# A change to a kernel

A Trainium2 kernel in Tile. Each change is traced through the code before it is run; then its result is given, and at the end why.

## The inputs

From the reference program:

~~~python
D_MODEL = 2048
BATCH = 1
SEQ = 512
DEPTH = 1
GRID_W = 64
MIX_WIDTH = D_MODEL
MLA_HEADS = 8
MLA_NOPE = 128
MLA_ROPE = 64
MLA_V = 128
MLA_Q_RANK = 512
MLA_KV_RANK = 256
ROPE_THETA = 10000.0
NA_HEADS = 8
NA_HEAD_DIM = 128
NA_ROWS_MAX = 8
NA_COLS = 16
D_FF = 4 * D_MODEL
Q_BLOCK = 128
NORM_EPS = 1e-6
MLA_WIDTH = MLA_HEADS * MLA_V
NA_WIDTH = NA_HEADS * NA_HEAD_DIM
MLA_QK = MLA_NOPE + MLA_ROPE
IN_COLS = MLA_Q_RANK + MLA_KV_RANK + MLA_ROPE + 3 * NA_WIDTH
kernel_name = "hybrid_mla_natten_sqrelu_block"
_drawn_inputs = setup_inputs
def setup_inputs(seed: int = 0) -> dict:
    key = jax.random.key(seed)
    ks = jax.random.split(key, 20)
    f32 = jnp.float32
    def nrm(k, shape, scale):
        return jax.random.normal(k, shape, f32) * scale
    def gain(k, n):
        return 1.0 + 0.02 * jax.random.normal(k, (DEPTH, n), f32)
    return {
        "x": jax.random.normal(ks[0], (BATCH, SEQ, D_MODEL), f32),
        "attn_norm_g": gain(ks[1], D_MODEL),
        "w_in": nrm(ks[2], (DEPTH, D_MODEL, IN_COLS), D_MODEL ** -0.5),
        "q_norm_g": gain(ks[3], MLA_Q_RANK),
        "w_uq": nrm(ks[4], (DEPTH, MLA_Q_RANK, MLA_HEADS * MLA_QK), MLA_Q_RANK ** -0.5),
        "kv_norm_g": gain(ks[5], MLA_KV_RANK),
        "w_ukv": nrm(ks[6], (DEPTH, MLA_KV_RANK, MLA_HEADS * (MLA_NOPE + MLA_V)), MLA_KV_RANK ** -0.5),
        "na_rpb": nrm(ks[7], (DEPTH, NA_HEADS, 2 * NA_ROWS_MAX - 1, 2 * NA_COLS - 1), 0.5),
        "mla_out_norm_g": gain(ks[8], MLA_WIDTH),
        "na_out_norm_g": gain(ks[9], NA_WIDTH),
        "w_out": nrm(ks[10], (DEPTH, MIX_WIDTH, D_MODEL), MIX_WIDTH ** -0.5),
        "mlp_norm_g": gain(ks[11], D_MODEL),
        "w_ff1": nrm(ks[12], (DEPTH, D_MODEL, D_FF), D_MODEL ** -0.5),
        "w_ff2": nrm(ks[13], (DEPTH, D_FF, D_MODEL), (1.5 * D_FF) ** -0.5),
        "final_norm_g": 1.0 + 0.02 * jax.random.normal(ks[14], (D_MODEL,), f32),
    }
def setup_inputs(seed=0):
    import zlib
    import numpy as np
    out = dict(_drawn_inputs(seed))
    spreads = {}
    factors = {'q_norm_g': 5.861,
     'kv_norm_g': 3.314,
     'mla_out_norm_g': 5.713,
     'na_out_norm_g': 5.424,
     'mlp_norm_g': 4.31,
     'final_norm_g': 2.8}
    for name, (base, spread) in spreads.items():
        noise = np.random.default_rng([zlib.crc32(name.encode()), seed]).standard_normal(out[name].shape)
        drawn = base * np.exp(spread * noise) if base else spread * noise
        out[name] = __import__('jax').numpy.asarray(drawn.astype(out[name].dtype))
    for name, factor in factors.items():
        out[name] = (out[name] * factor).astype(out[name].dtype)
    return out
~~~

## The kernel

This version passes the check below. Parts that the changes do not touch are left out, as marked.

~~~python
from contextlib import ExitStack
import numpy as np
import concourse.bass as bass
import concourse.tile as tile
from concourse import mybir
from concourse.masks import make_identity
from concourse._compat import with_exitstack
F32 = mybir.dt.float32
F32R = mybir.dt.float32r
AF = mybir.ActivationFunctionType
ALU = mybir.AluOpType
AX = mybir.AxisListType
PSUM = bass.MemoryType.PSUM
P = 128
D = 2048
S = 512
NM = S // P
DFF = 8192
QR, KVR, RP = 512, 256, 64
NCC = QR + KVR + RP
H = 8
QK = 192
EPS = 1e-6
MLA_SCALE = QK ** -0.5
NA_SCALE = 128 ** -0.5
UNIT = 1024
CH = [512] + [1024] * 7 + [512]
NSP = 3
G_MLP, G_Q, G_KV, G_A, G_N, G_IN, G_END = 0, 16, 20, 22, 30, 38, 54
@with_exitstack
def block_kernel(ctx, tc, x, xT, w_c, w_ckv, w_qkv, w_uqn, w_uqr, w_ukv, rpb, gcols, w_out, w_ff1, w_ff2, w_ff2s, g_fin,
                 cs, mask, out):
    nc = tc.nc
    KD = D // P
    stacks = {}
    def open_pool(name, bufs=1, **kw):
        e = ExitStack()
        p = e.enter_context(tc.tile_pool(name=name, bufs=bufs, **kw))
        stacks[name] = e
        return p
    def close_pool(name):
        stacks.pop(name).close()
    const = open_pool("const", side="left")
    wp = open_pool("wp", side="left")
    ps_mm = open_pool("ps_mm", space=PSUM)
    ps_ax = open_pool("ps_ax", space=PSUM)
    def mmt(name):
        return ps_mm.tile([P, 512], F32, name=name, tag="mm", bufs=4)
    def sct(name):
        return ps_ax.tile([P, 512], F32, name=name, tag="sc", bufs=2)
    def trt(name):
        return ps_ax.tile([P, 512], F32, name=name, tag="tr", bufs=1)
    def pvt(name):
        return ps_ax.tile([P, 512], F32, name=name, tag="pv", bufs=1)
    def raw_unit(src, name):
        n = src.shape[-1]
        raw = wp.tile([P, UNIT], F32, name=name + "r", tag="raw", bufs=3)
        nc.sync.dma_start(out=raw[:, :n], in_=src)
        return raw[:, :n]
    def unit_bufs(name):
        return [wp.tile([P, UNIT], F32R, name=f"{name}{t}", tag=t, bufs=4) for t in ("hi", "lo")]
    def unit(src, k, name):
        raw = raw_unit(src, name)
        n = src.shape[-1]
        u = [t[:, :n] for t in unit_bufs(name)]
        split(u[0], u[1], raw)
        return [t.rearrange("p (k n) -> p k n", k=k) for t in u]
    def split(hi, lo, src, scale=None):
        if scale is None:
            i = nc.scalar.copy(hi, src)
            nc.vector.tensor_tensor(out=lo, in0=src, in1=hi.bitcast(F32), op=ALU.subtract)
        else:
            i = nc.scalar.activation(hi, src, AF.Copy, scale=scale)
            nc.vector.scalar_tensor_tensor(out=lo, in0=src, scalar=scale, in1=hi.bitcast(F32),
                                           op0=ALU.mult, op1=ALU.subtract)
        return i
    def mm3(ps, a, b, first, last):
        (ah, al), (bh, bl) = a, b
        nc.tensor.matmul(ps, ah, bh, start=first, stop=False)
        nc.tensor.matmul(ps, ah, bl, start=False, stop=False)
        nc.tensor.matmul(ps, al, bh, start=False, stop=last)
    def scaled_copy(i, dst, src, scale):
        if i % 2 == 0:
            nc.scalar.activation(dst, src, AF.Copy, scale=scale)
        else:
            nc.vector.tensor_scalar(out=dst, in0=src, scalar1=scale, scalar2=None, op0=ALU.mult)
    def pair(u, k, cs_):
        return tuple(t[:, k, cs_] for t in u)
    ident = const.tile([P, P], F32, name="ident")
    make_identity(nc, ident)
    nhalf = const.tile([P, 4], F32, name="nhalf")
    nc.gpsimd.memset(nhalf, -0.5)
    ones = const.tile([P, P], F32, name="ones")
    nc.gpsimd.memset(ones, 1.0)
    gc = const.tile([P, G_END], F32, name="gc")
    nc.scalar.dma_start(out=gc, in_=gcols)
    css = const.tile([P, 2, NM, RP // 2], F32, name="css")
    stat = const.tile([P, 96], F32, name="stat")
    def rstd(dst, ss, n, cnt):
        nc.vector.tensor_scalar(out=dst, in0=ss, scalar1=1.0 / n, scalar2=EPS, op0=ALU.mult, op1=ALU.add)
        nc.gpsimd.tensor_tensor(out=dst, in0=dst, in1=nhalf[:, :cnt], op=ALU.pow)
    HR = RP // 2
    KH = KD // 2
    SQ_, RQ_, SX, RX, SP, SS_ = 8, 12, 40, 4, 64, 68
    hpool = open_pool("hpool", side="right")
    AT = [[hpool.tile([P, 3, 256], F32R, name=f"AT{k}_{j}") for j in range(2)] for k in range(KH)]
    AS = [[hpool.tile([P, 4, 256], F32R, name=f"AS{k}_{j}") for j in range(2)] for k in range(KH)]
    lat = open_pool("lat", side="right")
    cn = lat.tile([P, NM, QR], F32, name="cn")
    ckn = lat.tile([P, NM, KVR + RP], F32, name="ckn")
    krd = lat.tile([P, NM, 2, RP], F32, name="krd")
    jk = lat.tile([P, QR], F32, name="jk")
    ln = open_pool("ln", side="left")
    SO = (2, 3, 0, 1)
    def lnt(name, tag, w, bufs, dt=F32):
        return ln.tile([P, w], dt, name=name, tag=tag, bufs=bufs)
    def a21t(k):
        return [lnt(f"a21_{k}_{j}", f"a21{j}", 256, 2, F32R) for j in range(2)]
    rB = ln.tile([P, S], F32, name="rB")
    ab = ln.tile([P, S], F32, name="ab")
    a21_0 = a21t(0)
    xn0 = lnt("xn0", "xn", 1024, 1)
    def load_xT(k):
        t = ln.tile([P, 4, 256], F32, name=f"xt{k}", tag="xt", bufs=4)
        for j in range(2 if k == 0 else 1):
            w = 2 if k == 0 else 4
            nc.sync.dma_start(out=t[:, j * w:(j + 1) * w], in_=xT[k].rearrange("p (b n) -> p b n", b=4)[:, j * w:(j + 1) * w])
        return t
    xt0 = load_xT(0)
    x0 = xt0[:, :2].rearrange("p b n -> p (b n)")
    nc.vector.scalar_tensor_tensor(out=ab, in0=x0, scalar=-1.0, in1=x0, op0=ALU.mult, op1=ALU.max)
    rc = mmt("rc")
    for m in range(NM):
        nc.tensor.matmul(rc[:, m:m + 1], ab[:, SO[m] * P:(SO[m] + 1) * P], ones[:, :1], start=True, stop=True)
    sg, sc_ = stat[:, SS_:SS_ + NM], stat[:, SP:SP + NM]
    nc.vector.tensor_scalar(out=sg, in0=rc[:, :NM], scalar1=1.0 / P, scalar2=1e-3, op0=ALU.mult, op1=ALU.add)
    nc.vector.reciprocal(out=sc_, in_=sg)
    def spread(name, col, order, ab):
        ps = mmt(name)
        nc.vector.tensor_tensor(out=ab.rearrange("p (m n) -> p m n", m=NM), in0=ident.unsqueeze(1).broadcast_to([P, NM, P]),
                                in1=stat[:, col:col + NM].unsqueeze(2).broadcast_to([P, NM, P]), op=ALU.mult)
        for h in range(2):
            o = order[2 * h]
            nc.tensor.matmul(ps[:, h * 256:(h + 1) * 256], ones, ab[:, o * P:o * P + 256], start=True, stop=True)
        return ps
    rt_ = spread("rbt", SP, SO, ab)
    rB3 = rB.rearrange("p (b n) -> p b n", b=2)
    pcs = [mmt(f"pc{m}") for m in range(NM)]
    pks = [(sct, sct, trt, pvt)[m](f"pk{m}")[:, :KVR + RP] for m in range(NM)]
    def TT(out, a, b, op):
        nc.vector.tensor_tensor(out=out, in0=a, in1=b, op=op)
    def sums(k, xt):
        a21, a11, a22, a12 = (xt[:, b] for b in range(4))
        TT(a22, a21, a22, ALU.add)
        TT(a21, a11, a21, ALU.subtract)
        TT(a11, a22, a11, ALU.subtract)
        TT(a12, a12, a11, ALU.subtract)
        split(AS[k][0], AS[k][1], xt)
    pend = None
    for k in range(KH):
        xt = load_xT(k) if k else xt0
        for j in range(2):
            sc = nc.vector.scalar_tensor_tensor(out=xt[:, 2 * j:2 * j + 2], in0=xt[:, 2 * j:2 * j + 2],
                                                scalar=gc[:, G_IN + k + KH * j:G_IN + k + KH * j + 1],
                                                in1=rB3 if k else rt_.rearrange("p (b n) -> p b n", b=2), op0=ALU.mult, op1=ALU.mult)
        a21 = a21t(k) if k else a21_0
        if k == 0:
            with tc.issue_after(sc.ins):
                u = unit(w_c[k, 0], 2, f"wc{k}")
                u2 = unit(w_ckv[k, 0], 2, f"wk{k}")
            sa = split(AT[k][0], AT[k][1], xt[:, 1:4])
            split(a21[0], a21[1], xt[:, 0])
            with tc.issue_after(sa.ins):
                nc.scalar.copy(rB, rt_)
        else:
            with tc.issue_after(sa.ins):
                u = unit(w_c[k, 0], 2, f"wc{k}")
                u2 = unit(w_ckv[k, 0], 2, f"wk{k}")
            split(AT[k][0], AT[k][1], xt[:, 1:4])
            split(a21[0], a21[1], xt[:, 0])
# ... lines 181 to 183 left out
        for c in ((), (0,), (1,), (2,), (3,), (4,), (5,), (6, 7))[k]:
            xn = lnt(f"xn{c}", "xn", 1024, 1) if c else xn0
            nc.sync.dma_start(out=xn, in_=x[(c // 2) * P:(c // 2 + 1) * P, (c % 2) * 1024:(c % 2 + 1) * 1024])
            with tc.issue_after(sa.ins):
                nc.scalar.activation(xn, xn, AF.Square, accum_out=stat[:, SX + c:SX + c + 1])
        for j in range(2):
            for m in range(NM):
                ms = slice(m % 2 * P, (m % 2 + 1) * P)
                if j == 0 and m > 1:
                    a = tuple(t[:, ms] for t in a21)
                else:
                    a = tuple(t[:, (2 - m // 2 if j else 0), ms] for t in AT[k])
                st, sp_ = k == 0 and j == 0, k == KH - 1 and j == 1
                mm3(pcs[m], a, pair(u, j, slice(0, QR)), st, sp_)
                mm3(pks[m], a, pair(u2, j, slice(0, KVR + RP)), st, sp_)
    sums(*pend)
    nc.scalar.dma_start(out=css, in_=cs)
# ... lines 201 to 206 left out
        scaled_copy(m, cn[:, m], pcs[m], stat[:, RX + m:RX + m + 1])
    for m in range(NM):
        scaled_copy(m + 1, ckn[:, m], pks[m], stat[:, RX + m:RX + m + 1])
    close_pool("ln")
    rt_ = spread("rhot", RX, (0, 1, 2, 3), jk)
    n_d = tc.dram_tile([P * H, S], F32, name="n_d")
    a_d = tc.dram_tile([P * H, S], F32, name="a_d")
    g_d = tc.dram_tile([8, H, 47, 8], F32, name="g_d")
    b_d = tc.dram_tile([P, H, 256], F32, name="b_d")
    cq_d = tc.dram_tile([P, NM, QR], F32, name="cq_d")
    ckv_d = tc.dram_tile([P, NM, KVR], F32, name="ckv_d")
    kr_d = tc.dram_tile([P, NM, 2 * RP], F32, name="kr_d")
    q_d, k_d, v_d = ([tc.dram_tile([P, 1024], F32, name=f"{t}_d{p}") for p in range(4)] for t in "qkv")
    for qr in range(8):
        nc.gpsimd.dma_start(out=g_d[qr], in_=rpb[:, :, 7 - qr:15 - qr])
    for ql in range(16):
        nc.gpsimd.dma_start(out=b_d[ql * 8:(ql + 1) * 8],
                            in_=g_d[:, :, 15 - ql:47 - ql, :].rearrange("q h c r -> q h (c r)"))
    def opB(nm, src):
        u = unit_bufs(nm)
        split(u[0], u[1], src)
        return [t.rearrange("p (k n) -> p k n", k=8) for t in u]
    now, tasks = [0], []
    def hook():
        now[0] += 1
        while tasks and tasks[0][0] <= now[0]:
            tasks.pop(0)[2]()
    def at(due, fn):
        tasks.append((due, len(tasks), fn))
        tasks.sort(key=lambda t: t[:2])
    def strassen_t(nm, getA, b, m1, tile, v, t2):
        def prod(ps, a, bop, first):
            for kk in range(8):
                ah, al = getA(a, kk)
                bh, bl = (t[:, kk] for t in bop)
                kw = dict(skip_group_check=True)
                nc.tensor.matmul(ps, bh, ah, start=first and kk == 0, stop=False, **kw)
                nc.tensor.matmul(ps, bh, al, start=False, stop=False, **kw)
                nc.tensor.matmul(ps, bl, ah, start=False, stop=kk == 7, **kw)
            hook()
        b11, b21, b12, b22 = b
        PX, PY, PZ = mmt(f"px{nm}")[:, :256], mmt(f"py{nm}")[:, :256], mmt(f"pz{nm}")[:, :256]
        prod(PX, "a11", opB(f"ob11{nm}", b11), True)
        u2, z5 = tile("u2", 256), tile("z5", 256)
        nc.scalar.copy(m1, PX)
        prod(PY, "a12", opB(f"ob21{nm}", b21), True)
        TT(b11, b12, b11, ALU.subtract)
        TT(t2, b22, b11, ALU.subtract)
        prod(PX, "s2", opB(f"ot2{nm}", t2), False)
        TT(v[0][:, :256], PY, m1, ALU.add)
        nc.scalar.copy(u2, PX)
        prod(PZ, "s1", opB(f"ot1{nm}", b11), True)
        nc.scalar.copy(z5, PZ)
        TT(b12, b22, b12, ALU.subtract)
        prod(PX, "s3", opB(f"ot3{nm}", b12), False)
        TT(v[1][:, 256:], PX, z5, ALU.add)
        prod(PZ, "s4", opB(f"ob22{nm}", b22), False)
        TT(v[1][:, :256], PZ, u2, ALU.add)
        TT(t2, b21, t2, ALU.subtract)
        prod(PX, "a22", opB(f"ot4{nm}", t2), False)
        return PX
    nap = open_pool("nap", side="left")
    rho = nap.tile([P, S], F32, name="rho")
    nc.vector.tensor_copy(out=rho, in_=rt_)
    HA = {"a11": (0, AT), "a12": (2, AT), "a22": (1, AT), "s3": (0, AS), "s2": (1, AS), "s4": (3, AS), "s1": (2, AS)}
    def getH(a, kk):
        b, t = HA[a]
        return tuple(w[:, b] for w in t[kk])
    def latents(step):
        if step == 0:
            for m in range(NM):
                nc.scalar.activation(jk, cn[:, m], AF.Square, accum_out=stat[:, SQ_ + m:SQ_ + m + 1])
            rstd(stat[:, RQ_:RQ_ + NM], stat[:, SQ_:SQ_ + NM], QR, NM)
        if step == 1:
            for m in range(NM):
                nc.scalar.activation(jk[:, :KVR], ckn[:, m, :KVR], AF.Square, accum_out=stat[:, 16 + m:17 + m])
            rstd(stat[:, 20:24], stat[:, 16:20], KVR, NM)
        if step == 2:
            for m in range(NM):
                nc.scalar.activation(cn[:, m], cn[:, m], AF.Copy, scale=stat[:, RQ_ + m:RQ_ + m + 1])
            nc.sync.dma_start(out=cq_d, in_=cn)
        if step == 3:
            for m in range(NM):
                c = ckn[:, m, :KVR]
                nc.scalar.activation(c, c, AF.Copy, scale=stat[:, 20 + m:21 + m])
            nc.sync.dma_start(out=ckv_d, in_=ckn[:, :, :KVR])
        if step == 4:
            kt_ = jk.rearrange("p (j m r) -> p j m r", j=4, m=NM)
            x1, x2 = ckn[:, :, KVR:KVR + HR], ckn[:, :, KVR + HR:]
            for j, (a, f) in enumerate(((x1, css[:, 0]), (x2, css[:, 1]), (x1, css[:, 1]), (x2, css[:, 0]))):
                nc.vector.tensor_tensor(out=kt_[:, j], in0=a, in1=f, op=ALU.mult)
            nc.vector.tensor_tensor(out=krd[:, :, 0, :HR], in0=kt_[:, 0], in1=kt_[:, 1], op=ALU.subtract)
            nc.vector.tensor_tensor(out=krd[:, :, 0, HR:], in0=kt_[:, 2], in1=kt_[:, 3], op=ALU.add)
            nc.scalar.copy(krd[:, :, 1], krd[:, :, 0])
            nc.sync.dma_start(out=kr_d, in_=krd.rearrange("p m d r -> p m (d r)"))
    last = {}
    def na_proj(which, p):
        i = which * 4 + p
        nm = f"_{which}{p}"
        vt = nap.tile([P, 1024], F32, name=f"nv{nm}", tag="v", bufs=2)
        b = []
        for nh in range(2):
            for kh in range(2):
                src = w_qkv[kh, 2 * i + nh]
                if nh == 0:
                    b.append(raw_unit(src, f"nb{kh}{nm}"))
                else:
                    t = nap.tile([P, UNIT], F32, name=f"nb{kh}1{nm}", tag="b1", bufs=2)
                    nc.sync.dma_start(out=t, in_=src)
                    b.append(t)
        def tile(t, w):
            return nap.tile([P, w], F32, name=f"n{t}{nm}", tag=t, bufs=1)
        v = [vt[:, h * 512:(h + 1) * 512] for h in range(2)]
        PX = strassen_t(nm, getH, b, tile("m1", 256), tile, v, tile("t2", UNIT))
        if which < 2:
            nc.scalar.copy(v[0][:, 256:], PX)
            vv = vt.rearrange("p (h n) -> p h n", h=2)
            TT(vv, vv, rho.unsqueeze(1).broadcast_to([P, 2, S]), ALU.mult)
            if p == 3:
                last[which] = vt
            else:
                nc.scalar.dma_start(out=(q_d, k_d)[which][p], in_=vt)
            return
        nc.scalar.copy(v[0][:, 256:], PX)
        def rest():
            vn = nap.tile([P, NM, 256], F32, name=f"vn{p}", tag="v", bufs=2)
            for g in range(2):
                t = sct(f"vt{p}_{g}").rearrange("p (m h d) -> p m h d", m=2, h=2)
                for mm in range(2):
                    m = 2 * g + mm
                    for h in range(2):
                        nc.tensor.transpose(t[:, mm, h], v[h][:, m * P:(m + 1) * P], ident)
                for mm in range(2):
                    m = 2 * g + mm
                    nc.scalar.activation(vn[:, m].rearrange("p (h d) -> p h d", h=2), t[:, mm], AF.Copy,
                                         scale=stat[:, RX + m:RX + m + 1])
            nc.scalar.dma_start(out=v_d[p], in_=vn.rearrange("p m d -> p (m d)"))
        at(now[0] + 2, rest)
    for j in range(5):
        at(5 + 2 * j, lambda j=j: latents(j))
    for which in (2, 0, 1):
        na_proj(which, 0)
    close_pool("lat")
    na = open_pool("na", side="left")
    ssn = na.tile([P, S], F32, name="ssn")
    pbs = [na.tile([P, w], F32, name=f"pb{i}") for i, w in enumerate((256, 384, 384, 256))]
# ... lines 353 to 364 left out
    def na_load(h):
# ... lines 366 to 368 left out
        else:
            qT, kT = (na.tile([P, S], F32, name=f"n{t}{h}", tag=f"n{t}", bufs=1) for t in "qk")
            nc.sync.dma_start(out=qT, in_=q_d[p][:, h2 * S:(h2 + 1) * S])
            nc.sync.dma_start(out=kT, in_=k_d[p][:, h2 * S:(h2 + 1) * S])
        vn = na.tile([P, NM, P], F32, name=f"nvn{h}", tag="nv", bufs=1)
        nc.sync.dma_start(out=vn, in_=v_d[p].rearrange("p (m d) -> p m d", m=NM)[:, :, h2 * P:(h2 + 1) * P])
        bt = na.tile([P, 256], F32, name=f"bt{h}", tag="bt", bufs=1)
        nc.sync.dma_start(out=bt, in_=b_d[:, h, :])
        bm = na.tile([P, 3, 256], F32, name=f"bm{h}", tag="bm", bufs=1)
# ... lines 378 to 380 left out
    def na_steps(h, t0, gap):
        d = {}
        def start():
            d["in"] = na_load(h)
        at(t0 - 3, start)
        for i in range(4):
            t = t0 + int(i * gap)
            def s1(i=i):
                _, qT, kT, vn, bm = d["in"]
                nk, k0 = nks[i], k0s[i]
                sp = sct(f"ns{h}_{i}")
                nc.tensor.matmul(sp[:, :nk], qT[:, i * P:(i + 1) * P], kT[:, k0:k0 + nk], start=True, stop=True)
                pd = pbs[i][:, doff[i]:doff[i] + nk]
                nc.vector.scalar_tensor_tensor(out=pd, in0=sp[:, :nk], scalar=NA_SCALE,
                                               in1=bm[:, bvar[i], boff[i]:boff[i] + nk], op0=ALU.mult, op1=ALU.add)
                st = na.tile([P, 3], F32, name=f"nst{h}_{i}", tag="nst", bufs=4)
                nc.vector.tensor_reduce(out=st[:, 0:1], in_=pd, axis=AX.X, op=ALU.max, negate=True)
                nc.scalar.activation(pd, pd, AF.Exp, bias=st[:, 0:1], scale=1.0, accum_out=st[:, 1:2])
                nc.vector.reciprocal(out=st[:, 2:3], in_=st[:, 1:2])
                nc.vector.tensor_scalar(out=pd, in0=pd, scalar1=st[:, 2:3], scalar2=None, op0=ALU.mult)
            def s2(i=i):
                tp = trt(f"nt{h}_{i}")
                nb = nblk[i]
                for b in range(nb):
                    nc.tensor.transpose(tp[:, b * P:(b + 1) * P], pbs[i][:, b * P:(b + 1) * P], ident)
                d[i] = na.tile([P, 384], F32, name=f"npt{h}_{i}", tag="npt", bufs=2)
                nc.scalar.copy(d[i][:, :nb * P], tp[:, :nb * P])
            def s3(i=i):
                if i == 0:
                    d["po"] = pvt(f"no{h}")
                po, nb, vn = d["po"], nblk[i], d["in"][3]
                for b in range(nb):
                    nc.tensor.matmul(po[:, i * P:(i + 1) * P], vn[:, blk0[i] + b],
                                     d[i][:, b * P:(b + 1) * P], start=(b == 0), stop=(b == nb - 1))
                if i == 3:
                    finish_head(na, po, h, G_N, ssn, n_d, "n", 1)
            at(t, s1)
            at(t + 2, s2)
            at(t + 3, s3)
    def finish_head(pool, po, h, goff, ss, dst, tag, bufs=2):
        sq = pool.tile([P, S], F32, name=f"{tag}sq{h}", tag="fsq", bufs=1)
        og = pool.tile([P, S], F32, name=f"{tag}og{h}", tag="fog", bufs=bufs)
        nc.scalar.activation(og, po, AF.Copy, scale=gc[:, goff + h:goff + h + 1])
        if h == 0:
            nc.scalar.activation(ss, po, AF.Square)
        else:
            nc.scalar.activation(sq, po, AF.Square)
            nc.gpsimd.tensor_tensor(out=ss, in0=ss, in1=sq, op=ALU.add)
        nc.scalar.dma_start(out=dst[h * P:(h + 1) * P, :], in_=og)
    def token_rstd(ss, col, name):
        t = trt(name)
        for m in range(NM):
            nc.tensor.matmul(t[:, m:m + 1], ss[:, m * P:(m + 1) * P], ones[:, :1], start=True, stop=True)
        nc.vector.tensor_scalar(out=stat[:, col:col + NM], in0=t[:, :NM], scalar1=1.0 / (H * P), scalar2=EPS, op0=ALU.mult, op1=ALU.add)
        nc.gpsimd.tensor_tensor(out=stat[:, col:col + NM], in0=stat[:, col:col + NM], in1=nhalf[:, :NM], op=ALU.pow)
    RN, RA, R2, RF = 24, 28, 32, 36
    for p in range(4):
# ... lines 438 to 440 left out
        for h2 in range(2):
            na_steps(2 * p + h2, now[0] + (5 if p < 3 else 2) + 8 * h2, 2)
    close_pool("hpool")
    qsp = open_pool("qsp", side="right")
    qst = [qsp.tile([P, S], F32R, name=f"qst{h}") for h in range(H)]
    krh = qsp.tile([P, S], F32R, name="krh")
    krl = qsp.tile([RP, S], F32R, name="krl")
    cq = [qsp.tile([P, 4, S], F32R, name=f"cq{j}") for j in range(2)]
    ckv = [qsp.tile([P, 2, S], F32R, name=f"ckv{j}") for j in range(2)]
    ln = open_pool("ln", side="left")
    cnl = []
    for j in range(2):
        t = nap.tile([P, UNIT], F32, name=f"cnl{j}", tag="b1", bufs=2)
# ... lines 454 to 456 left out
    ckn = raw_unit(ckv_d.rearrange("p m n -> p (m n)"), "cknl").rearrange("p (m n) -> p m n", m=NM)
    hook()
    hook()
    for k in range(4):
        t = mmt(f"ct{k}")
        for m in range(NM):
            nc.tensor.transpose(t[:, m * P:(m + 1) * P], cn[m][:, k * P:(k + 1) * P], ident)
        split(cq[0][:, k], cq[1][:, k], t, gc[:, G_Q + k:G_Q + k + 1])
    hook()
    for k in range(2):
        t = mmt(f"kt{k}")
        for m in range(NM):
            nc.tensor.transpose(t[:, m * P:(m + 1) * P], ckn[:, m, k * P:(k + 1) * P], ident)
        split(ckv[0][:, k], ckv[1][:, k], t, gc[:, G_KV + k:G_KV + k + 1])
    hook()
    krs = raw_unit(kr_d.rearrange("p m n -> p (m n)"), "krs").rearrange("p (m n) -> p m n", m=NM)
    t = sct("krt")
# ... lines 474 to 479 left out
        raw = raw_unit(w_uqr[g, 0], f"wr{g}")
# ... lines 481 to 483 left out
    qrn = ln.tile([P, NM, H, 2, 2, HR], F32, name="qrn")
    for m in range(NM):
# ... lines 486 to 493 left out
        for d, (f0, f1, op) in enumerate(((cb, sb_, ALU.subtract), (sb_, cb, ALU.add))):
            o = qrn[:, m, :, 0, d]
            tmp = ln.tile([P, H, HR], F32, name=f"rt{m}_{d}", tag="rt", bufs=2)
# ... lines 497 to 500 left out
    def rope_T(h):
        t = sct(f"qt{h}")
        for m in range(NM):
            nc.tensor.transpose(t[:, m * P:(m + 1) * P], qrn[:, m, h].rearrange("p e d r -> p (e d r)"), ident)
        nc.scalar.copy(qst[h], t)
        lo = qst[h][RP:]
        nc.vector.tensor_tensor(out=lo, in0=t[RP:], in1=lo.bitcast(F32), op=ALU.subtract)
    RN, RA, R2, RF = 24, 28, 32, 36
    atq = open_pool("atq", side="right")
    def mla_weights(p):
        uq = unit(w_uqn[0, p], 4, f"wq{p}")
        return uq, unit(w_ukv[0, p], 2, f"wk{p}")
    def mla_qk(h, uq, u):
# ... lines 514 to 517 left out
        qq = [atq.tile([P, S], F32R, name=f"mqs{h}_{j}", tag=f"mq{j}", bufs=2) for j in range(2)]
# ... lines 519 to 522 left out
        kk = [atq.tile([P, S], F32R, name=f"mks{h}_{j}", tag=f"mk{j}", bufs=2) for j in range(2)]
        split(kk[0], kk[1], pk)
        return qq, kk
    def mla_v(p, u):
        v = [atq.tile([P, NM, 256], F32R, name=f"mv{p}_{j}", tag=f"mv{j}", bufs=2) for j in range(2)]
        for m in range(NM):
            pv_ = mmt(f"mvp{p}_{m}")
            for k in range(2):
                mm3(pv_[:, :256].rearrange("p (h c) -> p h c", h=2), tuple(c[:, k, m * P:(m + 1) * P] for c in ckv),
                    tuple(t[:, k].rearrange("p (h c) -> p h c", h=2)[:, :, 128:] for t in u), k == 0, k == 1)
            split(v[0][:, m], v[1][:, m], pv_[:, :256])
        return v
    def mla_attn(p, h2, q, k, v):
        h = 2 * p + h2
        po = pvt(f"mo{h}")
        for half in range(2):
            pT = [att.tile([P, NM, 256], F32R, name=f"mpt{h}_{half}_{j}", tag=f"mpt{j}", bufs=2) for j in range(2)]
            for qh in range(2):
# ... lines 541 to 546 left out
                st = att.tile([P, 4], F32, name=f"mst{h}_{i}", tag="mst", bufs=6)
                nc.vector.reduce_max(out=st[:, 0:1], in_=sp, axis=AX.X)
                nc.vector.tensor_scalar(out=st[:, 1:2], in0=st[:, 0:1], scalar1=-MLA_SCALE, scalar2=None, op0=ALU.mult)
                pb = att.tile([P, S], F32, name=f"mp{h}_{i}", tag="mp", bufs=3)
# ... lines 551 to 563 left out
    def mla_proj(h):
        p = h // 2
        if h % 2 == 0:
            wts[p] = mla_weights(p)
        qks[h] = mla_qk(h, *wts[p])
        if h % 2 == 0:
            vs[p] = mla_v(p, wts[p][1])
# ... lines 571 to 584 left out
    ssa = att.tile([P, S], F32, name="ssa")
# ... lines 586 to 590 left out
    def iot(name):
        return [iop.tile([P, UNIT], F32R, name=f"{name}_{j}", tag=f"io{j}", bufs=4) for j in range(2)]
    def load_T(src, i, name):
        t = [v.rearrange("p (k n) -> p k n", k=2) for v in iot(f"{name}{i}")]
        raw = wp.tile([P, UNIT], F32, name=f"{name}{i}r", tag="raw", bufs=3)
        rv = raw.rearrange("p (k n) -> p k n", k=2)
        nc.sync.dma_start(out=rv, in_=src.rearrange("(h p) n -> p h n", p=P)[:, 2 * i:2 * i + 2, :])
        split(t[0], t[1], rv)
        return t
    def out_half(aT, koff, n, evac, after=None, before=None):
        ps = [mmt(f"wo{koff}_{n}_{m}") for m in range(NM)]
        for g in range(4):
            u = unit(w_out[koff // 2 + g, n], 2, f"wo{koff}_{n}_{g}")
            for j in range(2):
                k = 2 * g + j
                for m in range(NM):
                    mm3(ps[m], tuple(t[:, j, m * P:(m + 1) * P] for t in aT[g]), pair(u, j, slice(0, 512)), k == 0, k == H - 1)
            if after is not None:
                after(g)
        if before is not None:
            before()
        for m in range(NM):
            evac(m, ps[m])
    aT = []
    xp0 = open_pool("xp0", side="left")
    X = [[xp0.tile([P, 512], F32, name=f"X0_{m}") for m in range(NM)]]
    nT = [load_T(n_d, i, "nT") for i in range(4)]
    def load_X(n):
        for m in range(NM):
            nc.sync.dma_start(out=X[n][m], in_=x[m * P:(m + 1) * P, n * 512:(n + 1) * 512])
    def swap_pools():
        token_rstd(ssa, RA, "ra")
        for name in ("att", "atq", "qsp"):
            close_pool(name)
        xpool = open_pool("xpool", side="left")
        X.extend([xpool.tile([P, 512], F32, name=f"X{n}_{m}") for m in range(NM)] for n in range(1, 4))
    for n in range(4):
        load_X(n)
        def ev(m, ps, n=n):
            xs = X[n][m]
            nc.vector.scalar_tensor_tensor(out=xs, in0=ps, scalar=stat[:, RN + m:RN + m + 1], in1=xs, op0=ALU.mult, op1=ALU.add)
        out_half(nT, 8, n, ev, (lambda g: aT.append(load_T(a_d, g, "aT"))) if n == 3 else None, swap_pools if n == 0 else None)
    ops1 = open_pool("ops1", side="right")
    hrp = open_pool("hrp", side="right")
    hr = hrp.tile([P, 8, S], F32, name="hr")
    hs_ = [hrp.tile([P, S], F32, name=f"hs{m}") for m in range(NM)]
    x_d = [tc.dram_tile([S, 512], F32, name=f"x_d{n}") for n in range(4)]
    ssx = const.tile([P, NM, 4], F32, name="ssx")
    ST = 48
    A = {k: [None, None] for k in ("a11", "a12", "a22", "s1", "s2", "s3", "s4")}
    def opt(pool, nm, g):
        if pool is iop:
            A[nm][g] = [v.rearrange("p (k n) -> p k n", k=4) for v in iot(f"{nm}_{g}")]
        else:
            A[nm][g] = [pool.tile([P, 4, 256], F32R, name=f"{nm}_{g}_{j}") for j in range(2)]
        return A[nm][g]
    def mix(n, t, pools, pool4):
        g = n % 2
        gks = [gc[:, G_MLP + 4 * n + j:G_MLP + 4 * n + j + 1] for j in range(4)]
        lo_, hi_ = hr[:, 4 * g:4 * g + 4, :256], hr[:, 4 * g:4 * g + 4, 256:]
        if n < 2:
            for j in range(4):
                nc.scalar.activation(hr[:, 4 * g + j], t[j], AF.Copy, scale=gks[j])
            o = opt(pools, "a11", g)
            split(o[0], o[1], lo_)
            TT(lo_, lo_, hi_, ALU.subtract)
            o = opt(pools, "s3", g)
            split(o[0], o[1], lo_)
            return None
        o = opt(pools, "a12", g)
        for j in range(4):
            split(o[0][:, j], o[1][:, j], t[j][:, :256], gks[j])
        for j in range(4):
            nc.vector.scalar_tensor_tensor(out=lo_[:, j], in0=t[j][:, 256:], scalar=gks[j], in1=lo_[:, j],
                                           op0=ALU.mult, op1=ALU.subtract)
        o = opt(pools, "s2", g)
        split(o[0], o[1], lo_)
        for j in range(4):
            nc.vector.scalar_tensor_tensor(out=hi_[:, j], in0=t[j][:, 256:], scalar=gks[j], in1=hi_[:, j],
                                           op0=ALU.mult, op1=ALU.add)
        o = opt(pools, "s1", g)
        split(o[0], o[1], hi_)
        for j in range(4):
            nc.vector.scalar_tensor_tensor(out=lo_[:, j], in0=t[j][:, :256], scalar=gks[j], in1=lo_[:, j],
                                           op0=ALU.mult, op1=ALU.subtract)
        o = opt(pool4, "s4", g)
        split(o[0], o[1], lo_)
        def rest(pool):
            o = opt(pool, "a22", g)
            for j in range(4):
                split(o[0][:, j], o[1][:, j], t[j][:, 256:], gks[j])
        return rest
    for n in range(4):
        def ev(m, ps, n=n):
            xs = X[n][m]
            nc.vector.scalar_tensor_tensor(out=xs, in0=ps, scalar=stat[:, RA + m:RA + m + 1], in1=xs, op0=ALU.mult, op1=ALU.add)
        out_half(aT, 0, n, ev)
        if n == 3:
            first = [iop.tile([P, UNIT], F32, name=f"b{kh}1_0", tag=f"io{kh}", bufs=4) for kh in range(2)]
            for kh in range(2):
                nc.sync.dma_start(out=first[kh], in_=w_ff1[kh, 1])
        hs = hs_
        for m in range(NM):
# ... lines 694 to 702 left out
        for j in range(4):
            b = (sct, trt, sct, pvt)[j](f"ht{n}_{j}")
            for m in range(NM):
                nc.tensor.transpose(b[:, m * P:(m + 1) * P], hs[m][:, j * P:(j + 1) * P], ident)
            t.append(b)
        if n == 3:
            close_pool("xpool")
            close_pool("xp0")
            rk = open_pool("rk", side="left")
        rest = mix(n, t, *((ops1, ops1) if n < 3 else (iop, rk)))
        if n == 2:
            rest(ops1)
        for m in range(NM):
            jk = hs[m]
            nc.scalar.activation(jk, hs[m], AF.Square, accum_out=ssx[:, m, n:n + 1])
    close_pool("hrp")
    vp = open_pool("vp", side="right")
    rest(vp)
    R2 = 32
    es = stat[:, ST + 8:ST + 8 + NM]
    nc.vector.reciprocal(out=es, in_=stat[:, ST:ST + NM])
    nc.vector.tensor_scalar(out=es, in0=es, scalar1=EPS, scalar2=None, op0=ALU.mult)
    nc.vector.reduce_sum(out=stat[:, R2:R2 + NM], in_=ssx, axis=AX.X)
    nc.vector.scalar_tensor_tensor(out=stat[:, R2:R2 + NM], in0=stat[:, R2:R2 + NM], scalar=1.0 / D, in1=es, op0=ALU.mult, op1=ALU.add)
    nc.vector.reciprocal(out=stat[:, R2:R2 + NM], in_=stat[:, R2:R2 + NM])
    NC_ = len(CH)
    home = [(c, q) for c in range(NC_) for q in range(CH[c] // 256)]
    f_d = [[tc.dram_tile([P, UNIT], F32, name=f"f_d{c}_{q}") for q in range(CH[c] // 256)] for c in range(NC_)]
    s_d = [[tc.dram_tile([P, UNIT], F32, name=f"s_d{c}_{q}") for q in range(CH[c] // 256)] for c in range(NC_)]
    def strassen(c):
        return 0 < c < NC_ - 1
    def blk(i, kh, nh):
        if nh == 0:
            return raw_unit(w_ff1[kh, 2 * i], f"b{kh}0_{i}")
        if i == 0:
            return first[kh]
        b = rk.tile([P, UNIT], F32, name=f"b{kh}1_{i}", tag=f"b{kh}1", bufs=2)
        nc.sync.dma_start(out=b, in_=w_ff1[kh, 2 * i + 1])
        return b
    def sb(pool, nm, i, w, bufs):
        return pool.tile([P, w], F32, name=f"{nm}_{i}", tag=nm, bufs=bufs)
    def getA(a, kk):
        return tuple(t[:, kk % 4] for t in A[a][kk // 4])
    def ff1_pair(i):
        b = [blk(i, kh, nh) for nh in range(2) for kh in range(2)]
        vt = sb(vp, "v", i, UNIT, 2)
        v = [vt[:, h * 512:(h + 1) * 512] for h in range(2)]
        t2 = sb(rk, "t2", i, UNIT, 1) if i else wp.tile([P, UNIT], F32, name="t2_0", tag="raw", bufs=3)
        PX = strassen_t(f"_{i}", getA, b, sb(rk, "m1", i, 256, 1), lambda t, w: sb(rk, t, i, w, 1), v, t2)
        nc.scalar.activation(v[0][:, 256:], PX, AF.Relu)
        for h in (1, 0):
            nc.scalar.activation(v[h], v[h], AF.Relu)
            nc.scalar.activation(v[h], v[h], AF.Square)
        c, q = home[i]
        nc.scalar.dma_start(out=f_d[c][q], in_=vt)
        if strassen(c):
            a11, a21, a12, a22 = (vt[:, j * 256:(j + 1) * 256] for j in range(4))
            st = sb(vp, "sv", i, UNIT, 2)
            s1, s2, s3, s4 = (st[:, j * 256:(j + 1) * 256] for j in range(4))
            TT(s1, a21, a22, ALU.add)
            TT(s3, a11, a21, ALU.subtract)
            TT(s2, s1, a11, ALU.subtract)
            TT(s4, a12, s2, ALU.subtract)
            nc.sync.dma_start(out=s_d[c][q], in_=st)
    for i in range(DFF // 256):
        ff1_pair(i)
    close_pool("rk")
    close_pool("vp")
    close_pool("ops1")
    fpool = open_pool("fpool", side="left")
    fsp = open_pool("fsp", side="left")
    sfp = open_pool("sfp", side="right")
    SF = [sfp.tile([P, 8, 2, 256], F32, name=f"SF{th}") for th in range(2)]
    def sf(m, n):
        return SF[m // 2][:, 2 * n:2 * n + 2, m % 2, :]
    F, SS = {}, {}
    def load_f(c, q):
        if q == 0:
            F[c] = []
        name = f"fa{c}_{q}"
        if c % 2 == 0:
            t = iot(name)
        else:
            t = [fpool.tile([P, UNIT], F32R, name=f"{name}_{j}", tag=f"f{j}", bufs=4) for j in range(2)]
        if c == 0:
            raw = raw_unit(f_d[c][q], name)
        else:
            raw = fsp.tile([P, UNIT], F32, name=name + "r", tag="fr", bufs=2)
            nc.sync.dma_start(out=raw, in_=f_d[c][q])
        split(t[0], t[1], raw)
        F[c].append([v.rearrange("p (b n) -> p b n", b=4) for v in t])
    def load_s(c, q):
        if q == 0:
            SS[c] = []
        raw = fsp.tile([P, UNIT], F32, name=f"sr{c}_{q}", tag="fr", bufs=2)
        nc.sync.dma_start(out=raw, in_=s_d[c][q])
        t = [fsp.tile([P, UNIT], F32R, name=f"fs{c}_{q}_{j}", tag=f"fs{q}{j}", bufs=1) for j in range(2)]
        split(t[0], t[1], raw)
        SS[c].append([v.rearrange("p (b n) -> p b n", b=4) for v in t])
    def fk(c, k, m):
        nk = CH[c] // 256
        b = 2 * (k // nk) + m // 2
        return tuple(x[:, b, m % 2 * P:(m % 2 + 1) * P] for x in F[c][k % nk])
    nf2 = [0]
    def f2t(name):
        i = nf2[0] % 8
        nf2[0] += 1
        return mmt(name) if i < 4 else (sct, sct, trt, pvt)[i - 4](name)
    def half(ap):
        return ap.rearrange("p (b n) -> p b n", b=2)
    def plain(c, n, k0, hook):
        ps = [f2t(f"f2_{c}_{n}_{m}") for m in range(NM)]
        ng = CH[c] // 256
        for g in range(ng):
            u = unit(w_ff2[k0 // 256 + g, n], 2, f"w2_{c}_{n}_{g}")
            hook()
            for j in range(2):
                k = 2 * g + j
                for m in range(NM):
                    mm3(ps[m], fk(c, k, m), pair(u, j, slice(0, 512)), k == 0, k == 2 * ng - 1)
        for m in range(NM):
            if c == 0:
                nc.scalar.copy(sf(m, n), half(ps[m]))
            else:
                TT(sf(m, n), half(ps[m]), sf(m, n), ALU.add)
    BLK = {"a11": 0, "a21": 1, "a12": 2, "a22": 3, "s1": 0, "s2": 1, "s3": 2, "s4": 3}
    def sprod(ps, c, a, b, first):
        kw = dict(skip_group_check=True)
        src = (F if a[0] == "a" else SS)[c]
        for mm in range(2):
            o = ps[:, mm, :]
            for kk in range(4):
                ah, al = (t[:, BLK[a], mm * P:(mm + 1) * P] for t in src[kk])
                bh, bl = (t[:, kk] for t in b)
                nc.tensor.matmul(o, ah, bh, start=first and kk == 0 and mm == 0, stop=False, **kw)
                nc.tensor.matmul(o, ah, bl, start=False, stop=False, **kw)
                nc.tensor.matmul(o, al, bh, start=False, stop=kk == 3, **kw)
    def sacc(ps, th, nb):
        TT(SF[th][:, nb], ps, SF[th][:, nb], ALU.add)
    def spair(c, j, hook):
        nm = f"{c}_{j}"
        kg = 2 * (c - 1)
        def ld(kh, nh):
            src = w_ff2s[kg + kh, 2 * j + nh]
            if nh == 0:
                return raw_unit(src, f"sb{kh}0_{nm}")
            b = fsp.tile([P, UNIT], F32, name=f"sb{kh}1_{nm}", tag=f"sb{kh}1", bufs=2)
            nc.sync.dma_start(out=b, in_=src)
            return b
        def opS(k, src):
            u = unit_bufs(f"{k}_{nm}")
            split(u[0], u[1], src)
            return [t.rearrange("p (k n) -> p k n", k=4) for t in u]
        b11, b21, b12, b22 = ld(0, 0), ld(1, 0), ld(0, 1), ld(1, 1)
        PX, PY, PZ = (half(f2t(f"s{x}{nm}")) for x in "xyz")
        t2 = fsp.tile([P, UNIT], F32, name=f"st2_{nm}", tag="st2", bufs=1)
        n1, n2 = 2 * j, 2 * j + 1
        sprod(PX, c, "a11", opS("sb11", b11), True)
        sacc(PX, 0, n1)
        sprod(PY, c, "a12", opS("sb21", b21), True)
        sacc(PY, 0, n1)
        TT(b11, b12, b11, ALU.subtract)
        TT(t2, b22, b11, ALU.subtract)
        hook()
        sprod(PX, c, "s2", opS("st2", t2), False)
        sacc(PX, 0, n2)
        sprod(PZ, c, "s1", opS("st1", b11), True)
        sacc(PZ, 1, n2)
        TT(b12, b22, b12, ALU.subtract)
        sprod(PX, c, "s3", opS("st3", b12), False)
        sacc(PX, 1, n2)
        hook()
        sprod(PZ, c, "s4", opS("sb22", b22), False)
        sacc(PZ, 0, n2)
        TT(t2, b21, t2, ALU.subtract)
        sprod(PX, c, "a22", opS("st4", t2), False)
        sacc(PX, 1, n1)
    def no_hook():
        pass
# ... lines 882 to 884 left out
    for c in range(NC_ - 1):
        nf = [(load_f, c + 1, q) for q in range(CH[c + 1] // 256)]
        ns_ = [(load_s, c + 1, q) for q in range(4)] if strassen(c + 1) else []
        def pop(lst):
            if lst:
                f, *a = lst.pop(0)
                f(*a)
# ... lines 892 to 895 left out
        def late():
            for _ in range(2):
                pop(todo)
        for n in range(NSP if strassen(c) else 0, 4):
            plain(c, n, k0, late)
        while todo:
# ... lines 902 to 905 left out
    gF = lpool.tile([P, D], F32, name="gF")
    nc.scalar.dma_start(out=gF, in_=g_fin.partition_broadcast(P))
    us = {}
    for n in range(4):
        for g in range(2):
            src = w_ff2[k0 // 256 + g, n]
            if n == 1:
                raw = raw_unit(src, f"wl{n}_{g}")
                u = iot(f"wl{n}_{g}")
                split(u[0], u[1], raw)
                us[n, g] = [t.rearrange("p (k n) -> p k n", k=2) for t in u]
                continue
            if n > 1:
                us[n, g] = unit(src, 2, f"wl{n}_{g}")
                continue
            raw = raw_unit(src, f"wl{n}_{g}")
            u = [lpool.tile([P, 2, 512], F32R, name=f"wl{n}_{g}_{j}") for j in range(2)]
            split(u[0].rearrange("p k n -> p (k n)"), u[1].rearrange("p k n -> p (k n)"), raw)
            us[n, g] = u
    RF = 36
    def load_x1(m):
        xs = [lpool.tile([P, 512], F32, name=f"xf{m}_{n}", tag="xf", bufs=16) for n in range(4)]
        for n in range(4):
            nc.sync.dma_start(out=xs[n], in_=x_d[n][m * P:(m + 1) * P, :])
        return xs
    def add_sf(m, xs):
        for n in range(4):
            nc.vector.scalar_tensor_tensor(out=half(xs[n]), in0=sf(m, n), scalar=stat[:, R2 + m:R2 + m + 1],
                                           in1=half(xs[n]), op0=ALU.mult, op1=ALU.add)
    xfs = [load_x1(m) for m in range(NM)]
    add_sf(0, xfs[0])
    for m in range(NM):
        jk = lpool.tile([P, S], F32, name=f"fj{m}", tag="fj", bufs=1)
# ... lines 939 to 979 left out
def kernel(**inputs):
# ... lines 981 to 983 left out
    def cols(g):
        return g.reshape(-1, P).T
# ... lines 986 to 991 left out
    def pack(w, k, n):
        kk, nn = w.shape
        return w.reshape(kk // (k * P), k, P, nn // n, n).transpose(0, 3, 2, 1, 4).reshape(kk // (k * P), nn // n, P, k * n)
# ... lines 995 to 1013 left out
    for name, v in feeds.items():
        v = np.ascontiguousarray(v)
        arrays[f"in_{name}_dram"] = v
        args.append(nc.dram_tensor(f"in_{name}_dram", v.shape, mybir.dt.from_np(v.dtype), kind="ExternalInput").ap())
    args.append(nc.dram_tensor("out_0_dram", (S, D), F32, kind="ExternalOutput").ap())
# ... lines 1019 to 1024 left out
~~~

## The check

Each version is built for the chip and then run in the instruction-level simulator with its race detector on. The run must end, and the outputs must be finite and agree with the reference within bounds. A version can fail by a data race, a semaphore race, a deadlock, NaN or inf, wrong values, a read of memory that it has not written, or a refusal by the build. The simulator fills memory that was never written with NaN and refuses most reads of bytes that still belong to an earlier tile. Tile gives a tile its slot at its first write; tiles of one tag take their slots in the order in which the code first writes them, while other ready work may be reordered; a deadlock over slots is found when the kernel is built.

## Change 1, to the kernel above

~~~diff
--- before.py
+++ after.py
@@ -234,37 +234,39 @@
     def at(due, fn):
         tasks.append((due, len(tasks), fn))
         tasks.sort(key=lambda t: t[:2])
-    def strassen_t(nm, getA, b, m1, tile, v, t2):
-        def prod(ps, a, bop, first):
-            for kk in range(8):
-                ah, al = getA(a, kk)
-                bh, bl = (t[:, kk] for t in bop)
-                kw = dict(skip_group_check=True)
-                nc.tensor.matmul(ps, bh, ah, start=first and kk == 0, stop=False, **kw)
-                nc.tensor.matmul(ps, bh, al, start=False, stop=False, **kw)
-                nc.tensor.matmul(ps, bl, ah, start=False, stop=kk == 7, **kw)
-            hook()
+    def prod(ps, getA, a, bop, first):
+        for kk in range(8):
+            ah, al = getA(a, kk)
+            bh, bl = (t[:, kk] for t in bop)
+            kw = dict(skip_group_check=True)
+            nc.tensor.matmul(ps, bh, ah, start=first and kk == 0, stop=False, **kw)
+            nc.tensor.matmul(ps, bh, al, start=False, stop=False, **kw)
+            nc.tensor.matmul(ps, bl, ah, start=False, stop=kk == 7, **kw)
+        hook()
+    def strassen_p1(nm, getA, b11):
+        PX = mmt(f"px{nm}")[:, :256]
+        prod(PX, getA, "a11", opB(f"ob11{nm}", b11), True)
+        return PX
+    def strassen_t(nm, getA, b, PX, tile, v, t2):
         b11, b21, b12, b22 = b
-        PX, PY, PZ = mmt(f"px{nm}")[:, :256], mmt(f"py{nm}")[:, :256], mmt(f"pz{nm}")[:, :256]
-        prod(PX, "a11", opB(f"ob11{nm}", b11), True)
-        u2, z5 = tile("u2", 256), tile("z5", 256)
+        PY, PZ = mmt(f"py{nm}")[:, :256], mmt(f"pz{nm}")[:, :256]
+        m1, u2, z5 = (tile(t, 256) for t in ("m1", "u2", "z5"))
         nc.scalar.copy(m1, PX)
-        prod(PY, "a12", opB(f"ob21{nm}", b21), True)
+        prod(PY, getA, "a12", opB(f"ob21{nm}", b21), True)
         TT(b11, b12, b11, ALU.subtract)
         TT(t2, b22, b11, ALU.subtract)
-        prod(PX, "s2", opB(f"ot2{nm}", t2), False)
+        prod(PX, getA, "s2", opB(f"ot2{nm}", t2), False)
         TT(v[0][:, :256], PY, m1, ALU.add)
         nc.scalar.copy(u2, PX)
-        prod(PZ, "s1", opB(f"ot1{nm}", b11), True)
+        prod(PZ, getA, "s1", opB(f"ot1{nm}", b11), True)
         nc.scalar.copy(z5, PZ)
         TT(b12, b22, b12, ALU.subtract)
-        prod(PX, "s3", opB(f"ot3{nm}", b12), False)
+        prod(PX, getA, "s3", opB(f"ot3{nm}", b12), False)
         TT(v[1][:, 256:], PX, z5, ALU.add)
-        prod(PZ, "s4", opB(f"ob22{nm}", b22), False)
+        prod(PZ, getA, "s4", opB(f"ob22{nm}", b22), False)
         TT(v[1][:, :256], PZ, u2, ALU.add)
         TT(t2, b21, t2, ALU.subtract)
-        prod(PX, "a22", opB(f"ot4{nm}", t2), False)
-        return PX
+        prod(PX, getA, "a22", opB(f"ot4{nm}", t2), False)
     nap = open_pool("nap", side="left")
     rho = nap.tile([P, S], F32, name="rho")
     nc.vector.tensor_copy(out=rho, in_=rt_)
@@ -317,7 +319,8 @@
         def tile(t, w):
             return nap.tile([P, w], F32, name=f"n{t}{nm}", tag=t, bufs=1)
         v = [vt[:, h * 512:(h + 1) * 512] for h in range(2)]
-        PX = strassen_t(nm, getH, b, tile("m1", 256), tile, v, tile("t2", UNIT))
+        PX = strassen_p1(nm, getH, b[0])
+        strassen_t(nm, getH, b, PX, tile, v, tile("t2", UNIT))
         if which < 2:
             nc.scalar.copy(v[0][:, 256:], PX)
             vv = vt.rearrange("p (h n) -> p h n", h=2)
@@ -743,12 +746,15 @@
         return pool.tile([P, w], F32, name=f"{nm}_{i}", tag=nm, bufs=bufs)
     def getA(a, kk):
         return tuple(t[:, kk % 4] for t in A[a][kk // 4])
-    def ff1_pair(i):
-        b = [blk(i, kh, nh) for nh in range(2) for kh in range(2)]
+    def ff1_p1(i):
+        b11 = blk(i, 0, 0)
+        return b11, strassen_p1(f"_{i}", getA, b11)
+    def ff1_pair(i, b11, PX):
+        b = [b11, blk(i, 1, 0), blk(i, 0, 1), blk(i, 1, 1)]
         vt = sb(vp, "v", i, UNIT, 2)
         v = [vt[:, h * 512:(h + 1) * 512] for h in range(2)]
-        t2 = sb(rk, "t2", i, UNIT, 1) if i else wp.tile([P, UNIT], F32, name="t2_0", tag="raw", bufs=3)
-        PX = strassen_t(f"_{i}", getA, b, sb(rk, "m1", i, 256, 1), lambda t, w: sb(rk, t, i, w, 1), v, t2)
+        t2 = sb(rk, "t2", i, UNIT, 1)
+        strassen_t(f"_{i}", getA, b, PX, lambda t, w: sb(rk, t, i, w, 1), v, t2)
         nc.scalar.activation(v[0][:, 256:], PX, AF.Relu)
         for h in (1, 0):
             nc.scalar.activation(v[h], v[h], AF.Relu)
@@ -764,8 +770,9 @@
             TT(s2, s1, a11, ALU.subtract)
             TT(s4, a12, s2, ALU.subtract)
             nc.sync.dma_start(out=s_d[c][q], in_=st)
+    p1 = [ff1_p1(i) for i in range(2)]
     for i in range(DFF // 256):
-        ff1_pair(i)
+        ff1_pair(i, *(p1[i] if i < 2 else ff1_p1(i)))
     close_pool("rk")
     close_pool("vp")
     close_pool("ops1")
~~~

### Trace

1. Hunks in order.
 - Hunk 1a: `prod` leaves `strassen_t`, becomes a function of the kernel body and gains a `getA` parameter. Matmul operands and flags are unchanged.
 - Hunk 1b: the new `strassen_p1` makes `px{nm}` (tag "mm", 4 bufs, one PSUM bank each), runs the "a11" product with `ob11`, and returns PX.
 - Hunk 1c: `strassen_t` takes PX instead of `m1`. It makes PY and PZ, then `m1, u2, z5` through `tile`, and returns nothing.
 - Hunk 2: `na_proj` calls `strassen_p1`, then `strassen_t`.
 - Hunk 3: `ff1_p1(i)` loads b11 (tag "raw", 3 bufs) and computes PX. `ff1_pair` takes both. `t2` for i=0 moves from tag "raw" to tag "t2" of `rk`.
 - Hunk 4: `p1` runs the first product for i=0 and i=1 before the loop; later trips call `ff1_p1(i)` just before `ff1_pair`.

2. Names. `prod` reads `opB`'s result through `bop`, `hook` and `nc`, all bound in the kernel body before the first call. The generator `(tile(t, 256) for t in ("m1", "u2", "z5"))` runs inside `strassen_t`, where `tile` is the parameter and not the module. In `na_proj` it gives the tags m1, u2, z5 with bufs=1. In `ff1_pair` the lambda gives `sb(rk, t, i, w, 1)`. These are the old names, shapes and pools, so every later line writes under the same name.

3. The returned PX. The old callers used `PX = strassen_t(...)`. The new ones bind PX from `strassen_p1` and discard the None. After the call, `nc.scalar.copy(v[0][:, 256:], PX)` and the Relu activation read the same view of the same bank, after the "a22" product.

4. `na_proj` order. Before: px first write, hook, copy to m1, then PY. Now the instruction order is identical, since making a tile gives no slot and slots go at first write. Hook count per projection: seven `prod` calls before, one plus six now. The due times in `tasks` (`at(5 + 2 * j, ...)`, `now[0] + 2`) therefore fall at the same places. Hooked tasks take sct, trt and pvt banks but no "mm" tile, so the order px, py, pz stands.

5. PSUM slots in ff1. Could keeping two PX tiles open run the four "mm" banks into a cycle? First-write order is px_0, px_1, py_0, pz_0, py_1, pz_1, px_2, py_2, and so on.
 - The first four need four banks, whose previous holders are the `wo` tiles of the last `out_half`, all read by `ev`.
 - In pair 0 nothing else asks for "mm".
 - In pair 1, py_1 needs one bank. py_0's last reader is `TT(v[0][:, :256], PY, m1, ALU.add)` in pair 0, and px_0 and pz_0 also end there. None of those readers depends on pair 1.
 - From i=2 on the order is the old one.
 No cycle forms.

6. Accumulation across the gap. px_1 opens with `start=first and kk == 0` and is continued by "s2" a whole pair later. The Trainium skill's PSUM page says `first_mm` clears bits over the 2 KiB bank holding the output, on the quadrants written. A [P, 512] F32 tile is 2048 bytes per partition, exactly one bank. The starts of py_0 and pz_0 fall in other banks, so px_1's bits and data survive. The first "s2" matmul of pair 1 adds to the a11 sum, as m1 and u2 require.

7. Does m1 still hold a11·b11 alone? In pair 0, `nc.scalar.copy(m1, PX)` is now written after the px_1 product, but still before `prod(PX, getA, "s2", ...)`. Tile orders that later write behind the read of the same tile. While ScalarE reads px_0, TensorE works on px_1 or py_0, in different banks, so the PSUM page's collision rule is not touched.

8. Tag "raw", 3 slots, run by hand. First writes are b00_0, b00_1, b10_0, b10_1, b00_2, b10_2.
 - The first three fill the slots once their earlier weight raws have been split; t2_0 no longer takes one.
 - b10_1 (pair 1) needs a slot. b00_0 is finished in pair 0 after `TT(b12, b22, b12, ...)` and the ot1 split have used b11 and its successors; its last uses all belong to pair 0.
 - b00_2 is asked for after pair 1 is written; b10_0's last read, `TT(t2, b21, t2, ...)`, lies in pair 0.
 - A middle trip such as i=16 asks for b00_16 and b10_16 against tiles of trips 14 and 15. The last trip, i=31, is alike.
 Each wait points only backwards in code.

9. b11 across the gap. b00_1 is read by `ob11_1` early and changed in place by `TT(b11, b12, b11, ALU.subtract)` in pair 1. Between the two nobody writes it: its slot cannot pass on before its last accessor, which is in pair 1. The early split therefore sees the raw b11 and the later subtract sees the same bytes.

10. Block order. The old list ran `for nh ... for kh`: (0,0), (1,0), (0,1), (1,1). The new list is b11, `blk(i, 1, 0)`, `blk(i, 0, 1)`, `blk(i, 1, 1)`: the same order for `b11, b21, b12, b22 = b`. For i=0 the last two still return `first[0]` and `first[1]`, loaded from `w_ff1[kh, 1]`. For i=1 they use the tags b01 and b11 of `rk`, 2 bufs each, first written in pair 1 as before.

11. hi and lo, 4 bufs each. ob11_0, ob11_1, ob21_0 and ot2_0 come in order. Each is consumed by the product that follows it, and TensorE issues the products in that same order. No product needs a buffer that a later one must release.

12. t2_0 in `rk`. Does it add space, or meet bytes of a closed pool too early? The tag already existed with [P, 1024] F32 and bufs=1 for i≥1, so the footprint is equal. `rk` is opened after `xpool` and `xp0` close, and its s4 tile is already written by `mix` at n=3, so reusing that region is ordered as for any other `rk` tile. `TT(t2, b22, b11, ...)` writes all 1024 columns before `ot2` reads them. t2_1 waits for t2_0's last reader, the ot4 split, in pair 0.

13. Operand A early. `p1` needs only "a11" for both groups, written by `mix` at n=0 and n=1 into `ops1`, which closes after the ff1 loop. The product of i=1 reads the same tiles as i=0 and nothing writes them.

14. Legality. No new engine and operand pair appears: matmuls are F32R into PSUM, and copies run PSUM to SBUF on ScalarE. The left-out lines near 438 presumably hold further `na_proj` calls; its signature is unchanged. Nothing left out decides the outcome.

15. Weighing. No fault was met in names, slots, accumulation or order. The riskiest new access is px_1's continuation in pair 1 after a whole pair of other groups; its own 2 KiB bank closes that. The forecast is that the version builds, runs to the end and gives the same values.

Verdict before the run: it passes the check (chance of passing: 94 in 100).

### Result

The version passed the check.

## Why change 1 passed

A near version deadlocked:

~~~text
DeadlockException: Deadlock detected!
Tile t2_0_7430 (needed by I-7466, InstTensorTensor from kernel.py::151) is waiting for a slot of tag 'raw' of pool 'wp' (bufs=3); all of that tag's slots are held by b00_0r_7365, b00_1r_7396, b10_0r_7427.
Tile b01_3_8084 (needed by I-8085, InstDMACopy from kernel.py::743) is waiting for a slot of tag 'b01' of pool 'rk' (bufs=2); all of that tag's slots are held by b01_1_7622, b01_2_7850.
Tile b11_3_8086 (needed by I-8087, InstDMACopy from kernel.py::743) is waiting for a slot of tag 'b11' of pool 'rk' (bufs=2); all of that tag's slots are held by b11_1_7624, b11_2_7852.
[cut]
~~~

From that version to this one:

~~~diff
--- before.py
+++ after.py
@@ -754,5 +754,5 @@
         vt = sb(vp, "v", i, UNIT, 2)
         v = [vt[:, h * 512:(h + 1) * 512] for h in range(2)]
-        t2 = sb(rk, "t2", i, UNIT, 1) if i else wp.tile([P, UNIT], F32, name="t2_0", tag="raw", bufs=3)
+        t2 = sb(rk, "t2", i, UNIT, 1)
         strassen_t(f"_{i}", getA, b, PX, lambda t, w: sb(rk, t, i, w, 1), v, t2)
         nc.scalar.activation(v[0][:, 256:], PX, AF.Relu)
~~~

The likeliest place to break is tag "raw" of `wp`, with three slots. `p1 = [ff1_p1(i) for i in range(2)]` now loads b00_1 before pair 0 goes on, and b00_1 must last until pair 1, where `TT(b11, b12, b11, ALU.subtract)` changes it in place and the ot1 split reads it.

The near version still put t2_0 on "raw". First writes then ran b00_0, b00_1, b10_0, t2_0. The message shows t2_0 waiting while exactly those three hold the slots. None can go first: `TT(t2, b22, b11, ALU.subtract)`, t2_0's first write, itself reads b00_0; `TT(t2, b21, t2, ALU.subtract)` later reads b10_0; b00_1 is last read by pair 1's ot1 split, whose hi and lo tiles come in tag order after those of pair 0's ot2 split, which reads t2_0. That is a cycle. The waits of b01_3 and b11_3 follow from it, since their holders are used in pairs 1 and 2.

The original kernel kept t2_0 there safely because b00_1 was first written only in `ff1_pair(1)`, so the tag held b00_0, b10_0 and t2_0.

Here `t2 = sb(rk, "t2", i, UNIT, 1)` takes t2_0 off "raw". The fourth request is b10_1, which needs only b00_0's release in pair 0. The deciding rule, that a slot frees only after its tile's last accessor, is Tile's; the message shows the slots still held.

The trace in hindsight. The forecast was right. Step 8 decided it: it ran the three "raw" slots and noted that t2_0 no longer takes one, so every wait points backwards. Step 8 errs in one detail: it says "b00_0 is finished in pair 0 after `TT(b12, b22, b12, ...)` and the ot1 split". That subtract does not touch b00_0; the last accessor is the ot1 split, issued just before it, still in pair 0. Step 14's "presumably hold further `na_proj` calls" is a guess about left-out lines. The pass settles the doubts on mm slots and the early first product in the simulator; the chip was not run.

To carry over. When a load is hoisted ahead of an earlier iteration's remaining work, list the first writes of its tag in order. Check that every tile requested while the hoisted one is held can get a slot from a tile whose last use does not depend on that request.
